# Re-homing attention-output operands and combination temporaries among the on-chip slots of the output-projection and second-norm stage

A Trainium2 kernel in Tile, reviewed for correctness before it was run.

## The reference

~~~python
import functools
import jax, jax.numpy as jnp
from jax import lax
import numpy as np
D_MODEL = 1024
BATCH = 1
SEQ = 1024
DEPTH = 1
DEC_BATCH = 8
DEC_SEQ = 1
PAST_LEN = 2048
PAGE_SIZE = 128
N_HEADS = 8
D_NOPE = 64
D_ROPE = 32
D_V = 64
Q_RANK = 384
KV_RANK = 256
ROPE_THETA = 10000.0
SM_SCALE = (D_NOPE + D_ROPE) ** -0.5
Q_BLOCK = 128
D_POOL = 512
POOL_WINDOWS = (2, 4, 8, 16)
N_POOL_GROUPS = len(POOL_WINDOWS)
POOL_GROUP = D_POOL // N_POOL_GROUPS
POOL_OUT_GROUP = D_MODEL // N_POOL_GROUPS
POOL_STATE = max(POOL_WINDOWS) - 1
D_FF = ((8 * D_MODEL // 3 + 255) // 256) * 256
IN_COLS = Q_RANK + KV_RANK + D_ROPE + D_POOL + 2 * D_MODEL
EPS = 1e-6
kernel_name = "mla_pool_parallel_gated_adaln_step"
def _rmsnorm(x, g):
    x32 = x.astype(jnp.float32)
    y = x32 * lax.rsqrt(jnp.mean(x32 * x32, axis=-1, keepdims=True) + EPS)
    return y.astype(x.dtype) * g
def _rope_cos_sin(pos):
    inv = 1.0 / (ROPE_THETA ** (jnp.arange(0, D_ROPE, 2, dtype=jnp.float32) / D_ROPE))
    ang = pos.astype(jnp.float32)[:, None] * inv[None, :]
    return jnp.cos(ang), jnp.sin(ang)
def _rope(x, cos, sin):
    x32 = x.astype(jnp.float32)
    x1, x2 = jnp.split(x32, 2, axis=-1)
    return jnp.concatenate([x1 * cos - x2 * sin, x2 * cos + x1 * sin], axis=-1).astype(x.dtype)
def _prompt_mla(q_nope, q_pe, c_kv, k_pe, w_uk, g_k_nope, w_uv):
    b, s = q_nope.shape[:2]
    nb = s // Q_BLOCK
    k_nope = _rmsnorm(jnp.einsum("bsr,rhd->bshd", c_kv, w_uk), g_k_nope)
    v = jnp.einsum("bsr,rhd->bshd", c_kv, w_uv)
    k_pos = jnp.arange(s)
    def block(args):
        qn, qp, start = args
        sc = (jnp.einsum("bqhd,bkhd->bhqk", qn, k_nope, preferred_element_type=jnp.float32)
              + jnp.einsum("bqhd,bkd->bhqk", qp, k_pe, preferred_element_type=jnp.float32)) * SM_SCALE
        q_pos = start + jnp.arange(Q_BLOCK)
        sc = jnp.where(k_pos[None, :] <= q_pos[:, None], sc, -jnp.inf)
        p = jax.nn.softmax(sc, axis=-1).astype(v.dtype)
        return jnp.einsum("bhqk,bkhd->bqhd", p, v)
    def to_blocks(t):
        return jnp.moveaxis(t.reshape(b, nb, Q_BLOCK, *t.shape[2:]), 1, 0)
    o = lax.map(block, (to_blocks(q_nope), to_blocks(q_pe), jnp.arange(nb) * Q_BLOCK))
    return jnp.moveaxis(o, 0, 1).reshape(b, s, N_HEADS, D_V)
def _sample_mla(q_nope, q_pe, c_kv, k_pe, cache_kv_latent, cache_k_rope, page_table, layer, w_uk, g_k_nope, w_uv):
    t = q_nope.shape[1]
    def one(args):
        pt, qn, qp, cn, kn = args
        lat = jnp.concatenate([cache_kv_latent[layer, pt].reshape(-1, KV_RANK), cn], axis=0)
        kpe = jnp.concatenate([cache_k_rope[layer, pt].reshape(-1, D_ROPE), kn], axis=0)
        past = lat.shape[0] - t
        k_nope = _rmsnorm(jnp.einsum("lr,rhd->lhd", lat, w_uk), g_k_nope)
        sc = (jnp.einsum("thd,lhd->htl", qn, k_nope, preferred_element_type=jnp.float32)
              + jnp.einsum("thd,ld->htl", qp, kpe, preferred_element_type=jnp.float32)) * SM_SCALE
        mask = jnp.arange(past + t)[None, :] <= past + jnp.arange(t)[:, None]
        p = jax.nn.softmax(jnp.where(mask, sc, -jnp.inf), axis=-1).astype(lat.dtype)
        o_lat = jnp.einsum("htl,lr->thr", p, lat)
        return jnp.einsum("thr,rhd->thd", o_lat, w_uv)
    return lax.map(one, (page_table, q_nope, q_pe, c_kv, k_pe))
def _multi_scale_pool(u_ext, pos0, n_out):
    b, l, _ = u_ext.shape
    u32 = u_ext.astype(jnp.float32)
    csz = jnp.concatenate([jnp.zeros((b, 1, D_POOL), jnp.float32), jnp.cumsum(u32, axis=1)], axis=1)
    i = jnp.arange(l - n_out, l)
    abs_pos = pos0 + i
    outs = []
    for g, w in enumerate(POOL_WINDOWS):
        cs = csz[:, :, g * POOL_GROUP:(g + 1) * POOL_GROUP]
        lo = jnp.maximum(i + 1 - w, 0)
        cnt = jnp.minimum(abs_pos + 1, w).astype(jnp.float32)
        outs.append((cs[:, i + 1] - cs[:, lo]) / cnt[None, :, None])
    mean = jnp.concatenate(outs, axis=-1)
    return (mean - u32[:, l - n_out:]).astype(u_ext.dtype)
def _layer(x, c, pos, attend, pool_prev, pool_pos0, w_ada, b_ada, g_norm1, w_in, g_q_lat, w_uq, g_kv_lat,
           g_q_nope, g_q_rope, g_k_rope, w_attn_o, w_pool, s_pool, w_out, g_norm2, w_gu, w_down):
    b, s, _ = x.shape
    mod = jax.nn.silu(c) @ w_ada + b_ada
    sh1, sc1, gt1, sh2, sc2, gt2 = jnp.split(mod[:, None, :], 6, axis=-1)
    h = _rmsnorm(x, g_norm1) * (1 + sc1) + sh1
    proj = h @ w_in
    idx = np.cumsum([Q_RANK, KV_RANK, D_ROPE, D_POOL, D_MODEL]).tolist()
    q_lat, c_kv, k_pe, u, gate_a, gate_b = jnp.split(proj, idx, axis=-1)
    q = jnp.einsum("bsr,rhd->bshd", _rmsnorm(q_lat, g_q_lat), w_uq)
    cos, sin = _rope_cos_sin(pos)
    q_nope = _rmsnorm(q[..., :D_NOPE], g_q_nope)
    q_pe = _rope(_rmsnorm(q[..., D_NOPE:], g_q_rope), cos[:, None, :], sin[:, None, :])
    c_kv = _rmsnorm(c_kv, g_kv_lat)
    k_pe = _rope(_rmsnorm(k_pe, g_k_rope), cos, sin)
    o = attend(q_nope, q_pe, c_kv, k_pe)
    a = jnp.einsum("bshd,hde->bse", o, w_attn_o)
    u_ext = jnp.concatenate([pool_prev, u], axis=1)
    d = _multi_scale_pool(u_ext, pool_pos0, s)
    bb = jnp.einsum("bsgc,gce->bsge", d.reshape(b, s, N_POOL_GROUPS, POOL_GROUP), w_pool).reshape(b, s, D_MODEL) * s_pool
    m = jax.nn.sigmoid(gate_a) * a + jax.nn.sigmoid(gate_b) * bb
    x = x + gt1 * (m @ w_out)
    h2 = _rmsnorm(x, g_norm2) * (1 + sc2) + sh2
    gg, up = jnp.split(h2 @ w_gu, 2, axis=-1)
    x = x + gt2 * ((jax.nn.silu(gg) * up) @ w_down)
    return x, c_kv, k_pe, u_ext[:, -POOL_STATE:]
def setup_inputs(seed: int = 0) -> dict:
    key = jax.random.key(seed)
    ks = iter(jax.random.split(key, 40))
    f32 = jnp.float32
    def nrm(shape, scale):
        return jax.random.normal(next(ks), shape, f32) * scale
    def gain(n):
        return 1.0 + 0.05 * jax.random.normal(next(ks), (DEPTH, n), f32)
    n_pages = PAST_LEN // PAGE_SIZE
    n_phys = (5 * DEC_BATCH * n_pages) // 4
    perm = jax.random.permutation(next(ks), n_phys)[: DEC_BATCH * n_pages]
    page_table = perm.reshape(DEC_BATCH, n_pages).astype(jnp.int32)
    return {
        "x_prompt": nrm((BATCH, SEQ, D_MODEL), 1.0),
        "x_sample": nrm((DEC_BATCH, DEC_SEQ, D_MODEL), 1.0),
        "cache_kv_latent": nrm((DEPTH, n_phys, PAGE_SIZE, KV_RANK), 1.0),
        "cache_k_rope": nrm((DEPTH, n_phys, PAGE_SIZE, D_ROPE), 1.0),
        "state_pool": nrm((DEPTH, DEC_BATCH, POOL_STATE, D_POOL), 1.0),
        "page_table": page_table,
        "c_prompt": nrm((BATCH, D_MODEL), 1.0),
        "c_sample": nrm((DEC_BATCH, D_MODEL), 1.0),
        "w_ada": nrm((DEPTH, D_MODEL, 6 * D_MODEL), D_MODEL ** -0.5),
        "b_ada": nrm((DEPTH, 6 * D_MODEL), 0.02),
        "g_norm1": gain(D_MODEL),
        "w_in": nrm((DEPTH, D_MODEL, IN_COLS), D_MODEL ** -0.5),
        "g_q_lat": gain(Q_RANK),
        "w_uq": nrm((DEPTH, Q_RANK, N_HEADS, D_NOPE + D_ROPE), Q_RANK ** -0.5),
        "g_kv_lat": gain(KV_RANK),
        "g_q_nope": gain(D_NOPE),
        "g_q_rope": gain(D_ROPE),
        "g_k_nope": gain(D_NOPE),
        "g_k_rope": gain(D_ROPE),
        "w_uk": nrm((DEPTH, KV_RANK, N_HEADS, D_NOPE), KV_RANK ** -0.5),
        "w_uv": nrm((DEPTH, KV_RANK, N_HEADS, D_V), KV_RANK ** -0.5),
        "w_attn_o": nrm((DEPTH, N_HEADS, D_V, D_MODEL), (N_HEADS * D_V) ** -0.5),
        "w_pool": nrm((DEPTH, N_POOL_GROUPS, POOL_GROUP, POOL_OUT_GROUP), POOL_GROUP ** -0.5),
        "s_pool": gain(D_MODEL),
        "w_out": nrm((DEPTH, D_MODEL, D_MODEL), D_MODEL ** -0.5),
        "g_norm2": gain(D_MODEL),
        "w_gu": nrm((DEPTH, D_MODEL, 2 * D_FF), D_MODEL ** -0.5),
        "w_down": nrm((DEPTH, D_FF, D_MODEL), D_FF ** -0.5),
    }
def reference(x_prompt, x_sample, cache_kv_latent, cache_k_rope, state_pool, page_table, c_prompt, c_sample,
              w_ada, b_ada, g_norm1, w_in, g_q_lat, w_uq, g_kv_lat, g_q_nope, g_q_rope, g_k_nope, g_k_rope,
              w_uk, w_uv, w_attn_o, w_pool, s_pool, w_out, g_norm2, w_gu, w_down):
    pos_p = jnp.arange(x_prompt.shape[1])
    pos_s = PAST_LEN + jnp.arange(x_sample.shape[1])
    yp, ys = x_prompt, x_sample
    lat_p, kr_p, pool_p, lat_s, kr_s, pool_s = [], [], [], [], [], []
    for l in range(DEPTH):
        shared = (w_ada[l], b_ada[l], g_norm1[l], w_in[l], g_q_lat[l], w_uq[l], g_kv_lat[l], g_q_nope[l],
                  g_q_rope[l], g_k_rope[l], w_attn_o[l], w_pool[l], s_pool[l], w_out[l], g_norm2[l],
                  w_gu[l], w_down[l])
        attend_p = functools.partial(_prompt_mla, w_uk=w_uk[l], g_k_nope=g_k_nope[l], w_uv=w_uv[l])
        attend_s = functools.partial(_sample_mla, cache_kv_latent=cache_kv_latent, cache_k_rope=cache_k_rope,
                                     page_table=page_table, layer=l, w_uk=w_uk[l], g_k_nope=g_k_nope[l],
                                     w_uv=w_uv[l])
        empty = jnp.zeros((yp.shape[0], 0, D_POOL), yp.dtype)
        yp, lp, kp, pp = _layer(yp, c_prompt, pos_p, attend_p, empty, 0, *shared)
        ys, lsm, ksm, psm = _layer(ys, c_sample, pos_s, attend_s, state_pool[l], PAST_LEN - POOL_STATE, *shared)
        lat_p.append(lp); kr_p.append(kp); pool_p.append(pp)
        lat_s.append(lsm); kr_s.append(ksm); pool_s.append(psm)
    return (yp, ys, jnp.stack(lat_p), jnp.stack(kr_p), jnp.stack(pool_p),
            jnp.stack(lat_s), jnp.stack(kr_s), jnp.stack(pool_s))
_drawn_inputs = setup_inputs
def setup_inputs(seed=0):
    import zlib
    import numpy as np
    out = dict(_drawn_inputs(seed))
    spreads = {}
    factors = {'cache_kv_latent': 4.802,
     'cache_k_rope': 8.0,
     'g_q_lat': 8.0,
     'g_q_nope': 8.0,
     'g_q_rope': 8.0,
     'g_k_nope': 8.0,
     's_pool': 3.064}
    for name, (base, spread) in spreads.items():
        noise = np.random.default_rng([zlib.crc32(name.encode()), seed]).standard_normal(out[name].shape)
        drawn = base * np.exp(spread * noise) if base else spread * noise
        out[name] = __import__('jax').numpy.asarray(drawn.astype(out[name].dtype))
    for name, factor in factors.items():
        out[name] = (out[name] * factor).astype(out[name].dtype)
    return out
~~~

## The kernel before

This version deadlocked:

~~~text
DeadlockException: Deadlock detected!
Tile wout_12022 (needed by I-12024, InstActivation from kernel.py::84) is waiting for a slot of tag 'w3' of pool 'W' (bufs=1); all of that tag's slots are held by wout_11840.
Tile wout_12115 (needed by I-12117, InstActivation from kernel.py::84) is waiting for a slot of tag 'w5' of pool 'W' (bufs=1); all of that tag's slots are held by wout_11929.
Tile fraw_12392 (needed by I-12393, InstDMACopy from kernel.py::1063) is waiting for a slot of tag 'fraw' (without tag= or offset=, a tile's tag is its name) of pool 'fw' (bufs=4); all of that tag's slots are held by fraw_12020, fraw_12113, fraw_12206, fraw_12299.
Tile sa2_12212 (needed by I-12214, InstDMACopy from kernel.py::942) is waiting for a slot of tag 'x4' of pool 'xo' (bufs=1); all of that tag's slots are held by gb2_11507.
Tile sa2_12305 (needed by I-12307, InstDMACopy from kernel.py::942) is waiting for a slot of tag 'x5' of pool 'xo' (bufs=1); all of that tag's slots are held by gb2_11511.
Tile sa2_12398 (needed by I-12400, InstDMACopy from kernel.py::942) is waiting for a slot of tag 'x6' of pool 'xo' (bufs=1); all of that tag's slots are held by gb2_11515.
Tile xr_12030 (needed by I-12031, InstDMACopy from kernel.py::1069) is waiting for a slot of tag 'xr' (without tag= or offset=, a tile's tag is its name) of pool 'xw' (bufs=2); all of that tag's slots are held by xr_11848, xr_11937.
[cut]
~~~

Parts that the change does not touch are left out, as marked.

~~~python
import numpy as np
from contextlib import ExitStack
import concourse.bacc as bacc
import concourse.bass as bass
import concourse.tile as tile
from concourse import mybir
from concourse.bass_utils import run_bass_kernel_spmd
F32 = mybir.dt.float32
F32R = mybir.dt.float32r
I32 = mybir.dt.int32
AF = mybir.ActivationFunctionType
ALU = mybir.AluOpType
AX = mybir.AxisListType
PSUM = bass.MemoryType.PSUM
DRAM = bass.MemoryType.DRAM
P = 128
DM = 1024
S = 1024
NB = 8
T = S + NB
C3 = T // 3
NCH = 3
H = 8
DN = 64
DR = 32
DH = DN + DR
QR = 384
KR = 256
NNAT = QR + KR + DR
DP = 512
FF = 2816
NF = FF // P
PAST = 2048
PG = 128
NPG = PAST // PG
NPHYS = 5 * NB * NPG // 4
EPS = 1e-6
SM = float(DH) ** -0.5
WINDOWS = (2, 4, 8, 16)
NEG = -1.0e30
T2 = T // 2
HC = T // 4
PUMP = (0,)
APUMP = (1,)
BATCHES = (3, 3, 2)
MB = max(BATCHES)
HB = 2
WNB = 3
WADA = 5
LATL = "vv"
GWL = 'p'
ADA = (0, 1, 1, 0)
ORD = 2
VL = "p"
HOLD = (None,) * 20
GAP = 0
WOE = 'pvppvppv'
PLW = (4, 8)
DLE = 'v'
KCE = 'p'
TKP, RPP, RPK = 1, 0, 0
PGB, LNB = 3, 4
PGN, RN = 2, 3
# ... lines 64 to 76 left out
class _K:
# ... lines 78 to 92 left out
    def weights(self, pool, src, kt, width, tag, eng="a", bufs=2, hbufs=None):
        nc = self.nc
        raw = pool.tile([P, kt, width], F32, name=tag + "_raw", tag=tag + "_raw", bufs=bufs)
        nc.sync.dma_start(raw, src)
        wh = pool.tile([P, kt, width], F32R, name=tag + "_hi", tag=tag + "_hi", bufs=hbufs or bufs)
        wl = pool.tile([P, kt, width], F32R, name=tag + "_lo", tag=tag + "_lo", bufs=hbufs or bufs)
# ... lines 99 to 103 left out
    def gate_weights(self, src, head=None):
        w = self.wts[self.nraw % 2].tile([P, 8, P], F32, name="wraw")
        self.nraw += 1
        x = self.nc.sync.dma_start(w, src)
        if head is not None:
            marks = self.group_dmas + self.head_dmas
            self.tc.add_manual_dep(x.ins, marks[head].ins.name,
# ... lines 111 to 113 left out
    def ada_unit(self, i, pool, psp, ptag, g=None, dst=None):
# ... lines 115 to 118 left out
        acc = psp.tile([P, 512], F32, name="ada_ps", tag=ptag)
# ... lines 120 to 125 left out
    def ada_pair(self, kt, pool, psp, hp):
        nc, I = self.nc, self.I
        acc = psp.tile([P, 512], F32, name="ada1", tag="tp")
        for n, i in enumerate((kt, 8 + kt)):
            if n:
                w = pool.tile([P, 8, P], F32, name="wada", bufs=WADA)
            else:
                w = hp.tile([P, T], F32, name=f"w{kt}", tag=f"hh{kt}")[:, :DM].rearrange("p (k m) -> p k m", k=8)
# ... lines 134 to 138 left out
        e = pool.tile([P, 2, P], F32, name="ada_e1", bufs=2)
# ... lines 140 to 151 left out
    def ada_sum(self, i, pool, acc, g, dst):
        nc = self.nc
        e = pool.tile([P, P], F32, name="ada_e", tag="ada_e", bufs=2)
# ... lines 155 to 170 left out
    def build(self):
        tc, nc, I, O = self.tc, self.nc, self.I, self.O
        with ExitStack() as ctx:
            const = ctx.enter_context(tc.tile_pool(name="const", bufs=1))
            dram = ctx.enter_context(tc.tile_pool(name="dram", bufs=1, space=DRAM))
            self.dram = dram
            def ld(name, shape, dt=F32):
                t = const.tile(shape, dt, name="c_" + name)
# ... lines 179 to 181 left out
            self.ident, self.bada, self.gvec, self.esel = (
                const.tile(list(I[n].shape), F32, name="c_" + n) for n in ("ident", "bada", "gvec", "esel"))
            self.eps = const.tile([P, 1], F32, name="eps")
            nc.vector.memset(self.eps, EPS)
            self.sT = const.tile([P, 8, 32], F32, name="sT")
            nc.vector.memset(self.sT, 0.0)
            nc.scalar.activation(self.sT[:, :, 0:9], cT, AF.Silu)
            self.mod = const.tile([P, 48, 9], F32, name="mod")
            self.a1 = const.tile([P, 8, 9], F32, name="a1")
            self.a2 = const.tile([P, 8, 9], F32, name="a2")
            self.ones = const.tile([P, P], F32, name="ones")
            nc.vector.memset(self.ones, 1.0)
            self.sga_d = dram.tile([8, P, T], F32, name="sga_d")
            self.gB_d = dram.tile([8, P, T], F32, name="gB_d")
            self.B_d = dram.tile([8, P, T], F32, name="B_d")
            self.nat_d = dram.tile([H, P, 8, 256], F32, name="nat_d")
            self.qs_d = dram.tile([NB, H, DH], F32, name="qs_d")
            self.ks_d = dram.tile([NB, H, DH], F32, name="ks_d")
            self.lat_s_d = dram.tile([NB, KR], F32, name="lat_s_d")
            self.o_d = dram.tile([4, P, T], F32, name="o_d")
            with ExitStack() as c:
                hp = c.enter_context(tc.tile_pool(name="hp", bufs=1, side="right"))
# ... lines 204 to 212 left out
    def front(self, hp, outer):
        tc, nc, I, O = self.tc, self.nc, self.I, self.O
        xs = [hp.tile([P, T], F32, name=f"x{kt}", tag=f"hl{kt}") for kt in range(8)]
        with ExitStack() as c:
            pst = c.enter_context(tc.tile_pool(name="ps1t", bufs=2, space=PSUM))
            self.ps = c.enter_context(tc.tile_pool(name="ps1", bufs=6, space=PSUM))
            wnp = c.enter_context(tc.tile_pool(name="wnp", bufs=1))
            self.wnh = wnp.tile([P, 8, NNAT], F32R, name="wnh")
            self.wnl = wnp.tile([P, 8, NNAT], F32R, name="wnl")
            wqp = c.enter_context(tc.tile_pool(name="wqp", bufs=1))
            gp = c.enter_context(tc.tile_pool(name="gtab", bufs=1))
            wkh = wqp.tile([P, 2, 2, 512], F32R, name="wkh")
            wkl = wqp.tile([P, 2, 2, 512], F32R, name="wkl")
            wqh = wqp.tile([P, 3, 768], F32R, name="wqh")
            wql = wqp.tile([P, 3, 768], F32R, name="wql")
            with tc.tile_pool(name="xp", bufs=1) as xp:
                tot = xp.tile([P, T], F32, name="rstd")
                for kt in range(8):
# ... lines 231 to 236 left out
                    else:
                        sq = xp.tile([P, T], F32, name="sq", bufs=2)
# ... lines 239 to 241 left out
                for kt in range(8):
                    self.ada_pair(kt, xp, pst, hp)
                    raw = xp.tile([P, NNAT], F32, name="wnraw", bufs=WNB)
# ... lines 245 to 247 left out
                sp = self.ps.tile([P, 16], F32, name="n1", tag="mm")
# ... lines 249 to 251 left out
                rs = xp.tile([P, 9], F32, name="rs1")
# ... lines 253 to 257 left out
                for i in range(NCH):
                    rb = self.ps.tile([P, 512], F32, name="rb", tag="mm")
# ... lines 260 to 267 left out
                h8 = xp.tile([P, 8, NB], F32, name="h8")
# ... lines 269 to 271 left out
                for kt in range(8):
                    h, sh = xp.tile([P, S], F32, name="h", bufs=HB), self.mod[:, kt, 8:9]
                    nc.vector.scalar_tensor_tensor(h, xs[kt][:, NB:], self.a1[:, kt, 8:9], rstd[:, NB:], op0=ALU.mult,
                                                   op1=ALU.mult)
                    hh = hp.tile([P, T], F32R, name="hh", tag=f"hh{kt}")
                    hl = hp.tile([P, T], F32R, name="hl", tag=f"hl{kt}")
# ... lines 278 to 293 left out
                gains = gp.tile([P, 832], F32, name="gains")
                rt = gp.tile([P, 9, 32], F32, name="rt")
# ... lines 296 to 298 left out
                for k in range(3):
                    raw = xp.tile([P, 768], F32, name="wqraw", tag="wada", bufs=WADA)
                    nc.sync.dma_start(raw, I["w_uq"][k * P:(k + 1) * P])
                    self.split(wqh[:, k], wql[:, k], raw, "a", "p")
                for i, nm in enumerate(("w_uk", "w_uv")):
                    for k in range(2):
                        raw = xp.tile([P, 512], F32, name="wkraw", tag="wada", bufs=WADA)
                        nc.sync.dma_start(raw, I[nm][k * P:(k + 1) * P])
                        self.split(wkh[:, i, k], wkl[:, i, k], raw, "a", "p")
            self.wts = [outer.enter_context(tc.tile_pool(name="wtp0", bufs=1, side="right"))]
            self.natural(c, pst, gains, tabs, first, wqh, wql, wkh, wkl)
    def pair(self):
        return [self.ps.tile([P, 512], F32, name=n, tag="mm") for n in ("pa", "pb")]
# ... lines 312 to 316 left out
    def tables(self, pool, gains, rt):
        nc, I = self.nc, self.I
        gqn, gqr, gkn, gkr = gains[:, 640:704], gains[:, 704:736], gains[:, 736:800], gains[:, 800:832]
        gqk = pool.tile([P, DN], F32, name="gqk")
# ... lines 321 to 323 left out
        for nm, g in (("q", gqr), ("k", gkr)):
            cc = pool.tile([P, 9, 32], F32, name="cc" + nm)
            ss = pool.tile([P, 9, 32], F32, name="ss" + nm)
# ... lines 327 to 334 left out
    def natural(self, c, pst, gains, tabs, first, wqh, wql, wkh, wkl):
        tc, nc, I, O = self.tc, self.nc, self.I, self.O
        sm = c.enter_context(tc.tile_pool(name="qsm", bufs=4))
        npool = c.enter_context(tc.tile_pool(name="nat", bufs=2))
        wk = c.enter_context(tc.tile_pool(name="qwk", bufs=2))
        gql, gkv = gains[:, 0:384], gains[:, 384:640]
        gqk, (ccq, ssq_t, cck, ssk_t) = tabs
        def norms(tt, pa, pb):
            samp = tt == 8
            ss = sm.tile([P, 3], F32, name="ss")
            junk = wk.tile([P, 768], F32, name="junk", tag="junk", bufs=1)
# ... lines 346 to 348 left out
            rs = sm.tile([P, 3], F32, name="rs")
            nc.scalar.activation(rs, ss, AF.Sqrt, bias=self.eps)
            nc.vector.reciprocal(rs, rs)
            ql = wk.tile([P, QR], F32, name="ql", bufs=3)
            nc.vector.scalar_tensor_tensor(ql, pa[:, :384], rs[:, 0:1], gql, op0=ALU.mult, op1=ALU.mult)
            ck = wk.tile([P, KR], F32, name="ck", bufs=3)
            nc.vector.scalar_tensor_tensor(ck, pb[:, :256], rs[:, 1:2], gkv, op0=ALU.mult, op1=ALU.mult)
            krx = sm.tile([P, DR], F32, name="krx")
            nc.vector.tensor_scalar(krx, pb[:, 256:288], rs[:, 2:3], None, ALU.mult)
            kr = sm.tile([P, DR], F32, name="kr")
            krt = sm.tile([P, DR], F32, name="krt")
# ... lines 360 to 368 left out
        def heads(tt, ql, ck, kr):
            samp = tt == 8
            qTh = wk.tile([P, 3, P], F32R, name="qTh")
            qTl = wk.tile([P, 3, P], F32R, name="qTl")
            cTh = wk.tile([P, 2, P], F32R, name="cTh")
            cTl = wk.tile([P, 2, P], F32R, name="cTl")
            tq = pst.tile([P, 3, P], F32, name="tq", tag="tp")
# ... lines 376 to 378 left out
            tcn = pst.tile([P, 2, P], F32, name="tcn", tag="tp")
# ... lines 380 to 382 left out
            out = npool.tile([P, H, 256], F32, name="nat")
            qd, kd, vd = out[:, :, 0:DH], out[:, :, DH:2 * DH], out[:, :, 2 * DH:256]
            sq = wk.tile([P, H, DH], F32, name="sqq", tag="junk", bufs=1)
            pqs = []
            for half in range(2):
                pq = self.ps.tile([P, 512], F32, name="pq", tag="mm")[:, :384]
# ... lines 389 to 394 left out
            ss = sm.tile([P, 24], F32, name="sq16")
            nc.vector.tensor_reduce(ss[:, 0:8], sq[:, :, 0:DN], axis=AX.X, op=ALU.add)
            nc.vector.tensor_reduce(ss[:, 8:16], sq[:, :, DN:DH], axis=AX.X, op=ALU.add)
            pk = self.ps.tile([P, 512], F32, name="pk", tag="mm")
            for k in range(2):
                _mm3(nc, pk, cTh[:, k], cTl[:, k], wkh[:, 0, k], wkl[:, 0, k], k == 0, k == 1)
            junk2 = wk.tile([P, 768], F32, name="junk2", tag="junk", bufs=1)
# ... lines 402 to 404 left out
            rq = sm.tile([P, 24], F32, name="rs16")
# ... lines 406 to 409 left out
            qx = npool.tile([P, H, DR], F32, name="qx", bufs=1)
            qxt = npool.tile([P, H, DR], F32, name="qxt", bufs=1)
# ... lines 412 to 423 left out
            else:
                pv = self.ps.tile([P, 512], F32, name="pv", tag="mm")
# ... lines 426 to 443 left out
    def gate_pools(self, c):
        tc = self.tc
        self.wts.append(c.enter_context(tc.tile_pool(name="wtp1", bufs=1, side="right")))
        wt = c.enter_context(tc.tile_pool(name="wtp", bufs=2, side="right"))
        self.nraw = self.nproj = 0
        gp = c.enter_context(tc.tile_pool(name="gp", bufs=1, side="right"))
        ev = c.enter_context(tc.tile_pool(name="ev", bufs=1, side="right"))
        ps = c.enter_context(tc.tile_pool(name="psg", bufs=2, space=PSUM))
        return gp, wt, ev, ps
    def proj(self, wpool, ps, src, tag="wt", head=None):
        nc = self.nc
        with _Urgent(self.tc, self.mark):
            raw = self.gate_weights(src, head)
            wh, wl = (self.wts[self.nproj % 2].tile([P, 8, P], F32R, name=tag + n) for n in ("_hi", "_lo"))
            self.nproj += 1
            self.split(wh, wl, raw, "a", GWL)
        for i in range(NCH):
            cs = slice(i * C3, (i + 1) * C3)
            acc = ps.tile([P, 512], F32, name="pj", tag="pj")[:, :C3]
# ... lines 463 to 465 left out
    def gates(self, gp, wt, ev, ps):
        tc, nc, I, O = self.tc, self.nc, self.I, self.O
        stT = gp.tile([P, 4, NB, 15], F32, name="stT")
        nc.sync.dma_start(stT, I["stT"])
        icnt = gp.tile([P, 4, 16], F32, name="icnt")
# ... lines 471 to 480 left out
        def gate_a(j):
            for i, cs, acc in self.proj(wt, ps, I["win_t"][4 + j], head=HOLD[1 + j + j // 2]):
                sa = ev.tile([P, C3], F32, name="sb", bufs=3)
# ... lines 484 to 488 left out
        for g in range(4):
            w = WINDOWS[g]
            u = ev.tile([P, T], F32, name="u")
# ... lines 492 to 497 left out
            so = ev.tile([P, NB, 15], F32, name="so")
# ... lines 499 to 503 left out
            while sh < w:
                b = ev.tile([P, T], F32, name="win", bufs=2)[:, NB:]
# ... lines 506 to 509 left out
            d = ev.tile([P, T], F32, name="d", tag="win", bufs=2)
# ... lines 511 to 514 left out
            st = ev.tile([P, NB], F32, name="st")
# ... lines 516 to 518 left out
            dh = ev.tile([P, T], F32R, name="dh")
            dl = ev.tile([P, T], F32R, name="dl")
# ... lines 521 to 523 left out
            for j in (2 * g, 2 * g + 1):
                wh, wl = self.weights(wt, I["wpool_t"][j], 1, P, "wpl", "a", bufs=2)
                for i in range(NCH):
                    cs = slice(i * C3, (i + 1) * C3)
                    pb = ps.tile([P, 512], F32, name="pj", tag="pj")[:, :C3]
                    _mm3(nc, pb, wh[:, 0], wl[:, 0], dh[:, cs], dl[:, cs], True, True)
                    bt = ev.tile([P, C3], F32, name="bt", bufs=2)
# ... lines 531 to 540 left out
        for j in range(8):
            for i, cs, acc in self.proj(wt, ps, I["win_t"][12 + j], head=HOLD[12 + j]):
                bt = ev.tile([P, C3], F32, name="bt", bufs=2)
                self.dma(bt, self.B_d[j][:, cs])
                sb = ev.tile([P, C3], F32, name="sb", bufs=3)
# ... lines 546 to 553 left out
    def attention(self):
        tc, nc, I, O = self.tc, self.nc, self.I, self.O
        with ExitStack() as c:
            wk = c.enter_context(tc.tile_pool(name="awk", bufs=2))
            sm = c.enter_context(tc.tile_pool(name="asm", bufs=4))
            c.enter_context(tc.tile_pool(name="gap", bufs=1)).tile([P, GAP], F32, name="gap") if GAP else None
            hd = c.enter_context(tc.tile_pool(name="ahd", bufs=2))
            pst = c.enter_context(tc.tile_pool(name="psat", bufs=2, space=PSUM))
            psv = c.enter_context(tc.tile_pool(name="psav", bufs=1, space=PSUM))
            psc = c.enter_context(tc.tile_pool(name="psc", bufs=3, space=PSUM))
            mask = wk.tile([P, 512], F32, name="mask", bufs=1)
            nc.sync.dma_start(mask, I["mask"])
            heads, self.head_dmas = {}, []
            def prep(h):
                nat = hd.tile([P, 8, 256], F32, name="natr", bufs=1)
                self.head_dmas.append(nc.sync.dma_start(nat, self.nat_d[h]))
                qk = [hd.tile([DH, S], F32R, name=n) for n in ("qh", "ql", "kh", "kl")]
                for n, c0 in enumerate((0, DH)):
                    for q4 in range(2):
                        tp = pst.tile([P, 512], F32, name="tp", tag="tp")
# ... lines 574 to 577 left out
                v = wk.tile([P, 8, 2, DN], F32R, name="v")
                self.split(v[:, :, 0], v[:, :, 1], nat[:, :, 2 * DH:256], "a", VL)
                heads[h] = (*qk, v)
            def scores(h, G):
                qh, ql, kh, kl, v = heads[h]
                pn = wk.tile([P, 2, S], F32, name="pn")
                for i in range(2):
                    qb = 2 * G + i
                    L = (qb + 1) * P
                    qs = slice(qb * P, qb * P + P)
                    mx = sm.tile([P, 6], F32, name="mx")
                    scs = []
                    for n, k0 in enumerate(range(0, L, 512)):
                        k1 = min(L, k0 + 512)
                        sc = psc.tile([P, 512], F32, name="sc", tag="sc")[:, :k1 - k0]
# ... lines 593 to 608 left out
            def values(h, G, pn):
                v = heads[h][4]
                nk = 2 * G + 2
                av = psv.tile([P, 512], F32, name="av", tag="av")
                def flip(kp):
                    tp = pst.tile([P, 2, 256], F32, name="tpp", tag="tp")
                    pTh = wk.tile([P, 2, 256], F32R, name="pTh")
                    pTl = wk.tile([P, 2, 256], F32R, name="pTl")
# ... lines 617 to 630 left out
                def mult(kp, pTh, pTl):
                    for s in range(2):
                        kb = 2 * kp + s
                        q0 = P if (kp == G and s == 1) else 0
                        vt = v[:, kb].rearrange("p a d -> p (a d)")
                        nc.tensor.matmul(av[:, q0:256], vt, pTh[:, s, q0:], start=(kb == 0), stop=False)
# ... lines 637 to 644 left out
                ot = wk.tile([DN, 256], F32, name="ot")
# ... lines 646 to 650 left out
            for h in range(H):
                for G in range(4):
                    if h == 0 and G == 0:
                        prep(0)
                    pn = scores(h, G)
                    if G == 2 and h + 1 < H:
                        prep(h + 1)
                    if pend:
# ... lines 659 to 662 left out
    def decode(self):
        tc, nc, I = self.tc, self.nc, self.I
        with ExitStack() as c:
            self.ap = c.enter_context(tc.tile_pool(name="dp", bufs=1))
            self.pg = c.enter_context(tc.tile_pool(name="dpg", bufs=2))
            self.sm = c.enter_context(tc.tile_pool(name="dsm", bufs=2))
            self.ak = c.enter_context(tc.tile_pool(name="dk", bufs=1))
            self.wk = c.enter_context(tc.tile_pool(name="dwk", bufs=2))
            self.psk = c.enter_context(tc.tile_pool(name="psk", bufs=3, space=PSUM))
            self.ps = c.enter_context(tc.tile_pool(name="psd", bufs=2, space=PSUM))
            self.psa = c.enter_context(tc.tile_pool(name="psda", bufs=1, space=PSUM))
# ... lines 674 to 699 left out
    def decode_setup(self):
# ... lines 701 to 703 left out
        qs = self.pg.tile([NB, H, DH], F32, name="qs", tag="ln", bufs=LNB)
        nc.sync.dma_start(qs, self.qs_d)
        ks = self.pg.tile([NB, H, DH], F32, name="ks", tag="ln", bufs=LNB)
        nc.sync.dma_start(ks, self.ks_d)
        self.pt = ap.tile([1, 2, NB * NPG], I32, name="pt")
        nc.sync.dma_start(self.pt, I["ptab"])
        nc.vector.tensor_scalar(self.pt, self.pt, 0, NPHYS - 1, ALU.max, ALU.min)
        self.wuh = self.ak.tile([P, 2, 528], F32R, name="wuh")
        self.wul = self.ak.tile([P, 2, 528], F32R, name="wul")
        raws = []
        for k in range(2):
            raw = self.wk.tile([P, 512], F32, name="wuraw", tag="dsq")
# ... lines 716 to 719 left out
        tq = ps.tile([P, 512], F32, name="tqr", tag="d")
        for h in range(H):
            nc.tensor.transpose(tq[:DR, h * NB:(h + 1) * NB], qs[:, h, DN:DH], self.ident[:NB, :NB])
        self.qr = self.ak.tile([P, NB, 4, H], F32, name="qr")
# ... lines 724 to 727 left out
        qc = self.pg.tile([NB, 512], F32, name="qc", tag="ln", bufs=LNB)
        nc.vector.tensor_copy(qc.rearrange("p (h d) -> p h d", d=DN), qs[:, :, 0:DN])
        tq = ps.tile([P, 512], F32, name="tqn", tag="d")
        for j in range(4):
            nc.tensor.transpose(tq[:, j * NB:(j + 1) * NB], qc[:, j * P:(j + 1) * P], self.ident[:NB, :NB])
        qT = sm.tile([P, 4, 2, NB], F32, name="qT")
# ... lines 734 to 737 left out
        wT = self.pg.tile([P, 4, KR], F32, name="wT", tag="pg", bufs=PGB)
        for j in range(4):
            tw = ps.tile([P, 512], F32, name="tw", tag="d")
# ... lines 741 to 743 left out
        qa = ps.tile([P, 2, 4, 2 * NB], F32, name="qap", tag="d")
# ... lines 745 to 748 left out
        qf = self.pg.tile([P, NB, 2, H], F32, name="qf", tag="ln", bufs=LNB)
        for k in range(2):
            nc.vector.tensor_copy(qf[:, :, k], qa[:, k].rearrange("p j (i b) -> p b (j i)", b=NB))
        self.qah = self.ak.tile([P, NB, 2, H], F32R, name="qah")
        self.qal = self.ak.tile([P, NB, 2, H], F32R, name="qal")
        self.split(self.qah, self.qal, qf, "a")
        pr = self.pg.tile([NB, H, DH], F32, name="pr", tag="ln", bufs=LNB)
        nc.vector.tensor_tensor(pr, qs, ks, op=ALU.mult)
        ss = sm.tile([NB, H], F32, name="ssel")
        nc.vector.tensor_reduce(ss, pr, axis=AX.X, op=ALU.add)
        bd = sm.tile([NB, NB, H], F32, name="bd")
        nc.vector.tensor_tensor(bd, ss.unsqueeze(1).to_broadcast([NB, NB, H]),
                                self.ident[:NB, :NB].unsqueeze(2).to_broadcast([NB, NB, H]), op=ALU.mult)
        t = ps.tile([P, 512], F32, name="ssp", tag="d")
        nc.tensor.matmul(t[:1, :64], self.ones[:NB, :1], bd.rearrange("p a b -> p (a b)"), start=True, stop=True)
        self.sself = ap.tile([1, NB, H], F32, name="sself")
        nc.scalar.activation(self.sself.rearrange("p a b -> p (a b)"), t[:1, :64], AF.Copy)
        self.oL = ap.tile([P, 2, NB, H], F32, name="oL")
    def page_ids(self, ids):
# ... lines 768 to 770 left out
        if len(self.page_dmas) >= 8:
            for x in ins:
                self.tc.add_manual_dep(x.ins, self.page_dmas[-8].ins.name,
                                       mybir.DependencyInfo(mybir.DependencyClass.NoSync,
                                                            mybir.DependencyReason.DATA), reason="page order")
        return regs
    def load_pages(self, dst, src, regs):
        for i, r in enumerate(regs):
            self.page_dmas.append(self.nc.sync.dma_start(dst[:, i], src[bass.ds(r, 1)].rearrange("o p c -> p (o c)")))
    def page_group(self, b, t4):
# ... lines 781 to 786 left out
        if t4 == 0 and b == self.first_of[b]:
            self.nr = wk.tile([P, 2, MB, NPG, H], F32, name="nr")
            self.ssq = wk.tile([P, MB, NPG, H], F32, name="ssq")
        pg = self.pg.tile([P, 4, 288], F32, name="pg", bufs=PGB)
# ... lines 791 to 796 left out
        kc = wk.tile([P, 4, DR], F32, name="kc")
        self.hi(KCE, kc, pg[:, :, KR:288])
        lat = []
        for i in range(0, 4, 2):
            lh = wk.tile([P, 2, KR], F32R, name="lh", bufs=4)
            ll = wk.tile([P, 2, KR], F32R, name="ll", bufs=4)
            self.split(lh, ll, pg[:, i:i + 2, 0:KR], "a", LATL[i // 2])
            lat.append((lh, ll))
        return (b, t4, kc, lat, self.nr, self.ssq)
    def group_scores(self, b, t4, kc, lat, nr, ssq):
        nc, wk, ps = self.nc, self.wk, self.ps
        j = b - self.first_of[b]
        def turn():
            tk = ps.tile([P, 512], F32, name="tk", tag="d")
            nc.tensor.transpose(tk[:, :P], kc.rearrange("p a b -> p (a b)"), self.ident)
            krT = wk.tile([P, P], F32, name="krT")
# ... lines 813 to 815 left out
        for i in range(4):
# ... lines 817 to 822 left out
            sq = wk.tile([P, 2, 4, DN], F32, name="dsq")
            for half, (m0, n, o) in enumerate(((0, 256, 0), (c0, 264, ck))):
                kn = self.psk.tile([P, 512], F32, name="kn", tag="kn")
# ... lines 826 to 832 left out
    def ropes(self, keep):
        nc = self.nc
        while len(self.turned) > keep:
            krT, b, nr, j, t4 = self.turned.pop(0)
            rp = self.ps.tile([P, 512], F32, name="rp", tag="d")
            nc.tensor.matmul(rp[:, :32], krT, self.qr[:, b].rearrange("p a b -> p (a b)"), start=True, stop=True)
            nc.vector.tensor_copy(nr[:, 1, j, t4 * 4:t4 * 4 + 4].rearrange("p a b -> p (a b)"), rp[:, :32])
    def decode_batch(self, f, m, nr, ssq):
# ... lines 841 to 846 left out
        S = ap.tile([P, MB, NPG + 1, H], F32, name="S")[:, :m]
# ... lines 848 to 852 left out
        C = m * H
        mx = sm.tile([P, 32], F32, name="dmx")
        nc.vector.tensor_reduce(mx[:, :C].rearrange("p (a b) -> p a b", b=H), S.rearrange("p a t b -> p a b t"),
                                axis=AX.X, op=ALU.max)
        tm = ps.tile([P, 512], F32, name="tm", tag="d")
        nc.tensor.transpose(tm[:C, :P], mx[:, :C], self.ident)
        m1 = sm.tile([32, 1], F32, name="m1")
        nc.vector.tensor_reduce(m1[:C], tm[:C, :P], axis=AX.X, op=ALU.max)
        dg = sm.tile([32, 32], F32, name="dg")
        nc.vector.tensor_scalar(dg[:C, :C], self.ident[:C, :C], m1[:C], None, ALU.mult)
        mb = ps.tile([P, 512], F32, name="mb", tag="d")
# ... lines 864 to 868 left out
        acc = self.psa.tile([P, 512], F32, name="dacc", tag="da")
        W = KR + 1
        regs = []
        def rnd(t):
            ln = self.pg.tile([P, MB, W], F32, name="ln", bufs=LNB)
# ... lines 874 to 881 left out
        def last():
            for j in range(m):
                ls = sm.tile([1, W], F32, name="lats", bufs=1)
# ... lines 885 to 888 left out
            tp = ps.tile([P, 512], F32, name="dtp", tag="d")
            tv = tp[:, :16 * m].rearrange("p (k j h) -> p k j h", k=2, j=m)
            for j in range(m):
                rr = sm.tile([NB, 1], F32, name="drr")
                nc.vector.reciprocal(rr, acc[32 * j:32 * j + 8, KR:W])
                ol = sm.tile([NB, KR], F32, name="dol")
# ... lines 895 to 897 left out
            nc.vector.tensor_copy(self.oL[:, :, f:f + m, :], tv)
        return [(lambda t=t: rnd(t)) for t in range(NPG)] + [last]
    def decode_out(self):
        nc, I, ps, wk = self.nc, self.I, self.ps, self.wk
        wuv = self.pg.tile([P, 2, 512], F32, name="wuv", tag="pg", bufs=PGB)
        nc.sync.dma_start(wuv, I["w_uv"].rearrange("(k p) c -> p k c", p=P))
        o = ps.tile([P, 4, NB], F32, name="dout", tag="d")
# ... lines 905 to 909 left out
        os = self.sm.tile([P, 4, NB], F32, name="dos")
        nc.vector.tensor_copy(os, o)
        nc.sync.dma_start(self.o_d[:, :, 0:NB].rearrange("a p c -> p a c"), os)
    def back(self, c):
        tc, nc, I, O = self.tc, self.nc, self.I, self.O
        M = c.enter_context(tc.tile_pool(name="M", bufs=1, side="right"))
        self.W = c.enter_context(tc.tile_pool(name="W", bufs=1))
        fw = self.fw = c.enter_context(tc.tile_pool(name="fw", bufs=4))
        self.sp = c.enter_context(tc.tile_pool(name="sp", bufs=1))
        self.x1_d = self.dram.tile([8, P, T], F32, name="x1_d")
        self.cmb_d = self.dram.tile([7, NF // 2, P, 2, HC], F32, name="cmb_d")
        self.ws_d = self.dram.tile([4, 4, P, NF // 2, P], F32, name="ws_d")
        m = self.m = lambda tag, name, dt=F32: M.tile([P, T2], dt, name=name, tag=tag)
        seg = self.seg = lambda ap, i: two(ap)[:, :, i * HC:(i + 1) * HC]
        with ExitStack() as r:
            pm = r.enter_context(tc.tile_pool(name="pm", bufs=2, space=PSUM))
            ps = r.enter_context(tc.tile_pool(name="psb", bufs=3, space=PSUM))
            xo = r.enter_context(tc.tile_pool(name="xo", bufs=1))
            xw = r.enter_context(tc.tile_pool(name="xw", bufs=2))
            os = [[None] * 4, [None] * 4]
            six = [m(f"c1_{8 + j}", "six") for j in range(8)]
            wl = [[m(f"c1_{24 + 2 * n + q}", "wl", F32R) for q in range(2)] for n in range(2)]
            sa, gb = [{}, {}], [{}, {}]
            mh, ml = [[], []], [[], []]
            def heads(k, i):
                ot = m(f"c1_{22 + i}" if k == 3 else f"c1_{16 + 2 * k + i}", "ot")
                nc.sync.dma_start(two(ot), seg(self.o_d[k], i))
                os[i][k] = [m(f"c0_{24 + 2 * i + n}" if k == 3 else f"c{i}_{2 * k + n}", "os", F32R) for n in range(2)]
                self.split(*os[i][k], ot, "a")
            def gates_in(i, j):
                sa[i][j] = xo.tile([P, T2], F32, name="sa2", tag=f"x{j}") if i else m(f"c1_{16 + j}", "sa2")
                gb[i][j] = m(f"c0_{16 + j}", "gb2") if i else xo.tile([P, T2], F32, name="gb2", tag=f"x{j}")
                nc.sync.dma_start(two(sa[i][j]), seg(self.sga_d[j], i))
                nc.sync.dma_start(two(gb[i][j]), seg(self.gB_d[j], i))
            def wo(j, n):
                raw = m(f"c0_{16 + j % 3}", "wo_raw")[:, :512].rearrange("p (k m) -> p k m", k=4)
                nc.sync.dma_start(raw, I["wo_t"][j])
                w = [m(f"c0_{19 + 2 * (j % 2) + z}", "wo", F32R)[:, :n * P].rearrange("p (k m) -> p k m", k=n)
                     for z in range(2)]
                self.split(*w, raw[:, 0:n], "a")
                return raw, w
            last = lambda j: [z[j // 4].rearrange("p (j n) -> p j n", n=T2 // 4)[:, j % 4, :P] for z in wl]
            def mix(i, j, t):
                nc.gpsimd.tensor_tensor(t, gb[i][j], t, op=ALU.add)
# ... lines 954 to 956 left out
            def rest(j):
                t = self.sp.tile([P, T2], F32, name="mt", tag=f"s{j % 4}")
                for h in range(2):
                    cs = slice(h * HC, (h + 1) * HC)
                    acc = pm.tile([P, 512], F32, name="pm", tag="pm")[:, :HC]
                    _mm3(nc, acc, *last(j), os[1][3][0][:, cs], os[1][3][1][:, cs], True, True)
                    nc.vector.tensor_tensor(t[:, cs], acc, six[j][:, cs], op=ALU.add)
                nc.vector.scalar_tensor_tensor(t, sa[1][j], 1.0, t, op0=ALU.add, op1=ALU.mult)
# ... lines 965 to 968 left out
            for j in range(8):
                raw, w = wo(j, 3)
                self.split(*last(j), raw[:, 3], "a")
                for h in range(2):
                    cs = slice(h * HC, (h + 1) * HC)
                    acc = pm.tile([P, 512], F32, name="pm", tag="pm")[:, :HC]
                    for k in range(3):
                        _mm3(nc, acc, w[0][:, k], w[1][:, k], os[1][k][0][:, cs], os[1][k][1][:, cs], k == 0, k == 2)
                    nc.scalar.activation(six[j][:, cs], acc, AF.Copy)
            for i in range(2):
# ... lines 979 to 984 left out
            onesr = xw.tile([P, P], F32R, name="onesr", bufs=1)
            nc.scalar.activation(onesr, self.ones, AF.Copy)
            for j in range(8):
                raw, w = wo(j, 4)
                acc = ps.tile([P, 2, 512], F32, name="pj", tag="mm")[:, :, :HC]
                for h in range(2):
                    cs = slice(h * HC, (h + 1) * HC)
                    for k in range(4):
                        _mm3(nc, acc[:, h], w[0][:, k], w[1][:, k], os[0][k][0][:, cs], os[0][k][1][:, cs], k == 0,
                             k == 3)
                t = self.sp.tile([P, T2], F32, name="mt", tag=f"s{j % 4}")
                nc.vector.scalar_tensor_tensor(two(t), two(sa[0][j]), 1.0, acc, op0=ALU.add, op1=ALU.mult)
                mix(0, j, t)
            def norm(i, x1, st, cm, tiles):
                rs = xw.tile([P, T2], F32, name="rstd2", bufs=1)
# ... lines 1000 to 1002 left out
                def act(j):
                    x = x1[j]
                    nc.vector.tensor_tensor(x, x, rs, op=ALU.mult)
                    if i == 0:
                        ts = xw.tile([P, NB], F32, name="gas")
# ... lines 1008 to 1011 left out
                def put(o, q, src):
                    self.split(cm[o][0][q // 2][:, q % 2], cm[o][1][q // 2][:, q % 2], src, "a")
                n1, n2 = slice(0, HC), slice(HC, T2)
                for o in range(2):
                    for q in range(4):
# ... lines 1017 to 1019 left out
                tm = tiles()
                for r2 in range(2):
                    for q in range(2):
                        b11, b21 = x1[4 * r2 + 2 * q], x1[4 * r2 + 2 * q + 1]
                        t1, t2, t3, t4 = (z[:, q * HC:(q + 1) * HC] for z in tm[r2])
                        nc.vector.tensor_tensor(t1, b11[:, n2], b11[:, n1], op=ALU.subtract)
                        nc.gpsimd.tensor_tensor(t3, b21[:, n2], b11[:, n2], op=ALU.subtract)
# ... lines 1027 to 1029 left out
                for o, k in ((2, 1), (3, 2), (4, 0), (5, None), (6, 3)):
                    for r2 in range(2):
# ... lines 1032 to 1034 left out
                        else:
                            self.split(cm[o][0][r2], cm[o][1][r2], tm[r2][k].rearrange("p (q n) -> p q n", q=2), "a")
                        yield
            def weights(f):
                raws = []
                for n in range(2):
                    raw = fw.tile([P, 8, P], F32, name="fraw")
                    nc.sync.dma_start(raw, I["wgu_t"][n * NF + f])
                    raws.append(raw)
                return self.left(raws[0][:, 0::2], raws[0][:, 1::2], raws[1][:, 0::2], raws[1][:, 1::2], 4)
            temps = lambda: [[self.sp.tile([P, T2], F32, name="tcm", tag=f"s{k}") for k in range(4)],
                             [xw.tile([P, T2], F32, name="tcm", tag=t) for t in ("sqh", "sqh", "sql", "sql")]]
            self.comb, todo = [], iter(())
            for i in range(2):
                st = ps.tile([P, 2, 512], F32, name="st2", tag="mm")[:, :, :HC]
                x1 = [xo.tile([P, T2], F32, name="x1b", tag=f"x{j}") if i else m(f"c1_{16 + j}", "x1a")
                      for j in range(8)]
                sqs = []
                def stat(j):
                    for h in range(2):
# ... lines 1055 to 1057 left out
                        else:
                            for n in range(2):
                                nc.tensor.matmul(st[:, h], onesr, sqs[j][n][:, cs], start=(j == 0 and n == 0), stop=False)
                for j in range(8):
                    raw = fw.tile([P, 8, P], F32, name="fraw")
                    nc.sync.dma_start(raw, I["wout_t"][j])
                    wh, wlo = (self.W.tile([P, 8, P], F32R, name="wout", tag=f"w{3 + 2 * (j % 2) + n}") for n in range(2))
# ... lines 1065 to 1067 left out
                    xr = xw.tile([P, T2], F32, name="xr")
                    nc.sync.dma_start(two(xr), seg(I["xT"][j], i))
                    acc = ps.tile([P, 2, 512], F32, name="pj", tag="mm")[:, :, :HC]
# ... lines 1071 to 1078 left out
                    if i == 0:
                        t = xw.tile([P, NB], F32, name="gas")
# ... lines 1081 to 1083 left out
                    sq = xw.tile([P, T2], F32, name="sq2", bufs=1)
# ... lines 1085 to 1087 left out
                    else:
                        sqs.append([xw.tile([P, T2], F32R, name=z, tag=z) for z in ("sqh", "sql")])
# ... lines 1090 to 1097 left out
                self.comb.append(self.combos(i))
                todo = norm(i, x1, st, self.comb[i], temps)
            first = weights(0)
            for _ in todo:
                pass
        self.feed_forward(c, gt2, weights, first)
    def combos(self, i):
        return [[[self.m(f"c{i}_{14 * r + 2 * o + hl}", "cmb", F32R).rearrange("p (q n) -> p q n", q=2)
                  for r in range(2)] for hl in range(2)] for o in range(7)]
    def sums(self, s, a11, a12, a21, a22):
# ... lines 1108 to 1112 left out
    def left(self, a11, a12, a21, a22, n):
        s = [self.sp.tile([P, T2], F32, name="scm", tag=f"s{k}")[:, :n * P].rearrange("p (k m) -> p k m", k=n)
# ... lines 1115 to 1117 left out
        for o, src in enumerate((a11, a12, s[1], s[2], s[0], s[3], a22)):
            w = self.W.tile([P, 8, P], F32R, name="wst", tag=f"w{o}")
            self.split(w[:, 0:n], w[:, 4:4 + n], src, "a")
            out.append((w[:, 0:n], w[:, 4:4 + n]))
        return out
    def feed_forward(self, c, gt2, weights, w):
        tc, nc, I, O = self.tc, self.nc, self.I, self.O
        ps = c.enter_context(tc.tile_pool(name="psf", bufs=8, space=PSUM))
        bank = lambda name: ps.tile([P, 512], F32, name=name, tag="f")
        def mm(acc, sh, sl, mh, ml, first, last, more):
            kw = dict(skip_group_check=True) if more else {}
            nc.tensor.matmul(acc, sh, mh, start=first and not more, stop=False, **kw)
            nc.tensor.matmul(acc, sh, ml, start=False, stop=False, **kw)
            nc.tensor.matmul(acc, sl, mh, start=False, stop=last, **kw)
        with tc.tile_pool(name="ffe", bufs=2) as ev:
            t = lambda name: ev.tile([P, HC], F32, name=name)
            units = [(j, p0, n) for j in range(4) for p0, n in ((0, 4), (4, 4), (8, 3))]
            st, b12 = [None, None], [None, None]
            for f in range(NF):
# ... lines 1137 to 1143 left out
                if f % 2 == 0:
                    st = [ev.tile([P, 7, HC], F32, name="stg", tag=f"stg{i}", bufs=1) for i in range(2)]
                    b12 = [ev.tile([P, HC], F32, name="b12", tag=f"b12{i}", bufs=1) for i in range(2)]
# ... lines 1147 to 1190 left out
                elif units:
                    j, p0, n = units.pop(0)
                    raws = []
                    for k in range(2):
                        raw = self.fw.tile([P, 8, P], F32, name="fraw")
# ... lines 1196 to 1198 left out
                    s = ev.tile([P, 4, 4, P], F32, name="dsum", bufs=1)
# ... lines 1200 to 1203 left out
        xp = c.enter_context(tc.tile_pool(name="xp2", bufs=1))
        xs = []
        for j in range(8):
            x = xp.tile([P, T], F32, name="xacc", tag=f"xa{j}")
            nc.sync.dma_start(x, self.x1_d[j])
            xs.append(x)
        smp = xp.tile([P, 8, NB], F32, name="smp")
        nc.vector.memset(smp, 0.0)
        def add(mt, i, h, acc, final):
            c0 = h * T2 + i * HC
            s0 = NB if c0 == 0 else 0
            x = xs[mt][:, c0 + s0:c0 + HC]
# ... lines 1216 to 1227 left out
        for n, (o, s, blk, dm, h, new, final) in enumerate((
# ... lines 1229 to 1232 left out
            for q in range(NP):
                z = self.sp.tile([P, T2], F32, name="cml", tag=f"s{q % 4}")
# ... lines 1235 to 1238 left out
            for j in range(4):
                ws = []
                for p0, k in ((0, 6), (6, 5)):
                    raw = self.fw.tile([P, 8, P], F32, name="fraw")[:, :k]
                    src = self.ws_d[s, j] if blk is None else I["wdn_t"][j + 4 * blk[0]][blk[1]]
                    nc.sync.dma_start(raw, src[:, p0:p0 + k])
                    hl = [self.W.tile([P, 8, P], F32R, name="wdn", tag=f"w{(2 * nw + z) % 6}")[:, :k] for z in range(2)]
# ... lines 1246 to 1255 left out
    def gate_late(self, i, pool, bank):
        nc = self.nc
        w = self.fw.tile([P, 8, P], F32, name="fraw")
# ... lines 1259 to 1265 left out
def _tables():
# ... lines 1267 to 1279 left out
    mask[:, 512 - P:] = np.where(np.arange(P)[None, :] <= np.arange(P)[:, None], f(0), f(NEG))
    return {"ropet": ropet, "icnt": icnt, "mask": mask, "esel": esel.reshape(P, 9), "ident": np.eye(P, dtype=f)}
def _coltiles(w):
    k, n = w.shape
    return w.reshape(k // P, P, n // P, P).transpose(2, 1, 0, 3)
def _layout(inp):
    a = {k: np.asarray(v) for k, v in inp.items()}
    x = np.concatenate([a["x_sample"][:, 0], a["x_prompt"][0]], 0)
    cc = np.concatenate([a["c_sample"], a["c_prompt"]], 0)
    vec = lambda v: v.reshape(-1, P).T
    w_in = a["w_in"][0]
    lat = a["cache_kv_latent"][0]
# ... lines 1292 to 1317 left out
    d.update(_tables())
    return {k: np.ascontiguousarray(v) for k, v in d.items()}
_OUT = {
    "yT": [8, P, T],
# ... lines 1322 to 1328 left out
def _program(arrays):
    nc = bacc.Bacc("TRN2", target_bir_lowering=False, num_devices=1)
    I = {k: nc.dram_tensor(k, v.shape, mybir.dt.from_np(v.dtype), kind="ExternalInput").ap() for k, v in arrays.items()}
    O = {k: nc.dram_tensor("o_" + k, s, F32, kind="ExternalOutput").ap() for k, s in _OUT.items()}
    with tile.TileContext(nc, schedule_with_timeline_sim=True) as tc:
        _K(tc, I, O).build()
    return nc
def kernel(**inputs):
    arrays = _layout(inputs)
# ... lines 1338 to 1340 left out
    y = o["yT"].reshape(DM, T).T
    return (np.ascontiguousarray(y[NB:])[None],
            np.ascontiguousarray(y[:NB])[:, None],
            o["lat_p"][None, None],
# ... lines 1345 to 1350 left out
~~~

## The change

The back stage runs the attention output projection, the gate mix, the `w_out` projection and the second norm over two token segments, within a nearly full SBUF. The change moves segment 0's split attention outputs for the first three head pairs out of the `c0_*` slots into the `w0`..`w2` slots of the weight pool, which are idle until the first feed-forward weights arrive. It also gives segment 0's combination temporaries the `c1_24`..`c1_27` slots, so they no longer share `sqh`/`sql` with segment 1's square sums. The arithmetic stays the same.

~~~diff
--- before.py
+++ after.py
@@ -933,9 +933,13 @@
             mh, ml = [[], []], [[], []]
             def heads(k, i):
                 ot = m(f"c1_{22 + i}" if k == 3 else f"c1_{16 + 2 * k + i}", "ot")
                 nc.sync.dma_start(two(ot), seg(self.o_d[k], i))
-                os[i][k] = [m(f"c0_{24 + 2 * i + n}" if k == 3 else f"c{i}_{2 * k + n}", "os", F32R) for n in range(2)]
+                if i == 0 and k < 3:
+                    z = self.W.tile([P, 2, T2], F32R, name="os", tag=f"w{k}")
+                    os[i][k] = [z[:, 0], z[:, 1]]
+                else:
+                    os[i][k] = [m(f"c0_{24 + 2 * i + n}" if k == 3 else f"c1_{2 * k + n}", "os", F32R) for n in range(2)]
                 self.split(*os[i][k], ot, "a")
             def gates_in(i, j):
                 sa[i][j] = xo.tile([P, T2], F32, name="sa2", tag=f"x{j}") if i else m(f"c1_{16 + j}", "sa2")
                 gb[i][j] = m(f"c0_{16 + j}", "gb2") if i else xo.tile([P, T2], F32, name="gb2", tag=f"x{j}")
@@ -1016,9 +1020,9 @@
                     for q in range(4):
                         act(2 * q + o)
                         put(o, q, x1[2 * q + o][:, n1])
                         yield
-                tm = tiles()
+                tm = tiles(i)
                 for r2 in range(2):
                     for q in range(2):
                         b11, b21 = x1[4 * r2 + 2 * q], x1[4 * r2 + 2 * q + 1]
                         t1, t2, t3, t4 = (z[:, q * HC:(q + 1) * HC] for z in tm[r2])
@@ -1041,10 +1045,13 @@
                     raw = fw.tile([P, 8, P], F32, name="fraw")
                     nc.sync.dma_start(raw, I["wgu_t"][n * NF + f])
                     raws.append(raw)
                 return self.left(raws[0][:, 0::2], raws[0][:, 1::2], raws[1][:, 0::2], raws[1][:, 1::2], 4)
-            temps = lambda: [[self.sp.tile([P, T2], F32, name="tcm", tag=f"s{k}") for k in range(4)],
-                             [xw.tile([P, T2], F32, name="tcm", tag=t) for t in ("sqh", "sqh", "sql", "sql")]]
+            def temps(i):
+                s = [self.sp.tile([P, T2], F32, name="tcm", tag=f"s{k}") for k in range(4)]
+                if i == 0:
+                    return [s, [m(f"c1_{24 + k}", "tcm") for k in range(4)]]
+                return [s, [xw.tile([P, T2], F32, name="tcm", tag=t) for t in ("sqh", "sqh", "sql", "sql")]]
             self.comb, todo = [], iter(())
             for i in range(2):
                 st = ps.tile([P, 2, 512], F32, name="st2", tag="mm")[:, :, :HC]
                 x1 = [xo.tile([P, T2], F32, name="x1b", tag=f"x{j}") if i else m(f"c1_{16 + j}", "x1a")
~~~

## The check

The check is the build for the chip, then a run in the instruction-level simulator with its race detector on. The run must end, and the outputs must be finite and agree with the reference within bounds. The ways it can end:

A. it passes
B. a data race: two accesses to the same memory (SBUF, PSUM or DRAM) that nothing orders, a PSUM bank conflict among them
C. a semaphore race: a wait that different increments can meet, or an increment or clear that is not ordered with a wait and can change what the wait sees
D. deadlock or hang: instructions wait on each other for ever, whether the build finds the cycle, the simulator stops, or the run times out
E. NaN or inf turns up in an output or on the way
F. wrong values: finite, but they differ from the reference by more than the check allows
G. a read of memory that was never written or still holds another tile's data, or an access out of bounds
H. the build refuses the kernel: no space, an operand or instruction that the hardware rules do not allow, or a check of the builder such as low-precision accumulation
I. the chip stops the program with an error

## The review, before the run

**The old cycle.** In the report, `sa2` is blocked on `x4`, `x5` and `x6`, held by segment 0's `gb2`. `x0`..`x3` do not appear. So four `mt` tiles got through `mix`'s gate add and then kept `s0`..`s3`. That fits their splits into `mh[0]`/`ml[0]` waiting for `c0_*` slots. The old `os[0]` held `c0_0`..`c0_5` until the j=7 projection, which itself needed a free `s{j%4}`. Moving `os[0][k<3]` out of `c0` breaks that cycle. `os[0][3]` and `os[1][3]` sit in `c0_24`..`c0_27`. The tags of `mh`/`ml` are in hidden lines, so this is inferred.

**New use of `w0`..`w2`.** `wout` uses `w{3 + 2 * (j % 2) + n}`, that is `w3`..`w6`. The next visible writer of `w0`..`w2` is `left()` through `first = weights(0)`, after both segments' loops. The last reads of `os[0]` are the `wo(j, 4)` matmuls, long before. One tile serves both halves and is released after all its readers, so there is no cycle.

**Shape and dtype.** `z` is `[P, 2, 516]` F32R. `z[:, 0]` and `z[:, 1]` are contiguous `[P, 516]` views. `split` already takes such slices (`wqh[:, k]`). Later `[:, cs]` covers 0..257 and 258..515. Every element is written before it is read.

**Segment 1 operands.** `c1_{2 * k + n}` equals the old expression for i=1. The branch `i == 0 and k < 3` leaves k=3 unchanged.

**Temporaries in `c1_24`..`c1_27`.** The earlier owner is `wl`, last read through `last(j)` in `rest(j)`. Segment 1's `w_out` loop needs the mixes made from `rest`, so all eight `rest` calls precede it, and `norm(0)` runs after segment 0. The next owner is `combos(1)` at 14r+2o+hl = 24..27 (r=1, o=5,6), first written in `norm(1)`. If `norm(0)` is drained before `todo` is replaced, ownership runs `wl` → `tcm` → `cmb` in code order. Each `tcm` is F32 with 516 columns, and q=0,1 write all of it.

**Python scoping.** `tiles(i)` uses `norm`'s own argument, not the outer loop variable. `temps(1)` keeps the `sqh`/`sql` pairs, free once segment 1's statistics are done. `sp` order is `rest`, `tcm(0)`, `scm`, `tcm(1)`, and none of these waits on a later one.

**Other slots.** `gb2` for segment 1 takes `c0_16`..`c0_23` after `wo_raw`/`wo`. `sa2` takes `x{j}` after `gb2` of segment 0, and `x1b` follows `sa2`. `x1a` follows `sa2` in `c1_16`..`c1_23`. No cycle is found.

**PSUM.** `pm` takes 2 banks and `psb` 3 × 2 banks, eight in all, unchanged. `st2` holds one `mm` slot and leaves two for accumulators.

**Space.** A shared tag takes its largest tile, so `w0`..`w2` grow from 4096 to 4128 bytes, 96 bytes in all. Estimate with 2080 bytes per padded T2 tile: M 116480, xo 16640, W 28768, fw 16384, sp 8320, xw about 17216, constants about 5000. That is about 208.8 kB against about 212,800 bytes (the Trainium skill's SBUF page gives about 208 KiB usable). The feed-forward pool is also close, but 96 bytes should not decide it.

**Ordering and numerics.** All new accesses go through tracked tiles, so Tile supplies the semaphores and no manual wait changes. The products and split precision are the same as before.

**Least trust.** The `norm(0)` generator being stepped inside segment 1's loop, and the hidden `mh`/`ml` tags. The deadlocked version never ran that far, so a second slot cycle or an undrained generator could still sit there. The visible lines show neither.

Chances: A 64%, B 2%, C 1%, D 15%, E 2%, F 8%, G 2%, H 5%, I 1%.

Forecast: A

## The result

The version passed the check. It also gave the right result on a Trainium2 chip.

## Why

**What the two results decide.** The earlier version deadlocked at build. This version built, passed the simulator check and gave the right result on the chip. The two versions differ only in where segment 0's `os` pairs for `k < 3` and the second four of segment 0's `tcm` tiles live, and each of those `os` pairs is now one tile. No run has only one of the two edits, so their separate effects are not run.

**The old cycle.** The tile numbers place the report in segment 0's `w_out` loop. `wout_11840` is on `w3` and `wout_11929` on `w5`, which are trips 0 and 1. The `fraw` numbers then step by 93 from 12020 in trip 2 to the waiter 12392 in trip 6. The two `xr` slots are held by trips 0 and 1. So no `w_out` trip had finished, which fits mixes that were not complete.

The `sa2` waiters on `x4`..`x6` are segment 1's, created in trips 4 to 6. They come later in code than the holders, segment 0's `gb2`. Those are read in `mix(0, j, t)`, so `mix(0, 4, t)` had not released `x4`.

A chain that fits, in code order:
- The old `os[0]` took `c0_0`..`c0_5` first, and every `wo(j, 4)` trip up to 7 reads it.
- Early trips put `t` in `s{j % 4}`, and `mix` then needs slots for `mh`/`ml`.
- If those slots lie in `c0_0`..`c0_5`, they wait for the earlier holder `os[0]`.
- Trip 4's `t` then waits for `s0`, held by trip 0's `t`.
- Trips 4, 5 and 6 fill the three `psb` slots, so trip 7's matmuls, the last readers of `os[0]`, never start.

The tags of `mh`/`ml` are in lines left out, so this step is inferred.

**`os` in `w0`..`w2`.** `wout` uses `w{3 + 2 * (j % 2) + n}`, that is `w3`..`w6`. The next printed writer of `w0`..`w2` is `first = weights(0)`, after both segments' loops. The last readers of `os[0]` are in the earlier `wo(j, 4)` loop, so the later owner waits on work that does not need it.

The pair is one tile, `z = self.W.tile([P, 2, T2], F32R, name="os", tag=f"w{k}")`. Two separate tiles on the one tag would have broken it. `W` has `bufs=1`, so the low part would wait for the high part, whose readers come after the low part is made. That variant is not run.

**`tcm` in `c1_24`..`c1_27`.** The earlier owner in the printed lines is `wl`, read through `last(j)` in `rest(j)`. The later owner is `combos(1)`, written in `norm(1)`. `m(f"c1_{24 + k}", "tcm")` gives the four live tiles four tags. One tag with `bufs=1` used twice would make the second wait for the first, while the combinations need both. The old form could repeat `sqh` and `sql` because `xw` has `bufs=2`. Where `rest` is called and where `norm(0)` is stepped are left out; the passing build shows that the order works.

**Space.** Each of `w0`..`w2` grows from 4096 to 4128 bytes per partition, 96 in all. The build accepted it.

**Numbers.** `split` fills both halves of `z`. The products still read `os[0][k][0]` and `os[0][k][1]`, so the arithmetic is unchanged.

**Not settled.** The evidence does not show whether the `temps(i)` edit was needed to end the deadlock or only loosens the sharing of `sqh`/`sql` between the segments.

## On a chip

A simulator pass does not show by itself that the matmuls written with `start=first and not more` find the hidden PSUM written-bits as they expect on the chip. The Trainium skill's "PSUM — Partial Sum Buffer" page says that these bits persist between kernels and that a mistake there gives wrong numbers without an error. Here the chip run shown was also right, which covers that run only.

## The review in hindsight

The forecast was right. The deciding step was following each re-homed tag through its owners in code order: `wout` stays on `w3`..`w6`, and "The next visible writer of `w0`..`w2` is `left()` through `first = weights(0)`". The same walk for `c1_24`..`c1_27` gave `wl`, then `tcm`, then `cmb`. The conditions it rested on, such as a drained `norm(0)`, were stated as conditions.

Two steps were looser than they read. "`x0`..`x3` do not appear. So four `mt` tiles got through" draws on absence from a list marked as cut. The words "the j=7 projection, which itself needed a free `s{j%4}`" skip a link: those matmuls need one of the three `psb` slots, and the evacuation into `s{j % 4}` is what frees it. The review also did not count the tile numbers, which place the stalled `sa2` loads in trips 4 to 6 of segment 0's `w_out` loop. None of these points changed the forecast.

## What to carry to other kernels

When tiles move to other tags to break a slot deadlock, list each tag's owners in code order. Check that every earlier owner's last reader can run without the later owner. On a tag with `bufs=1`, two tiles cannot be live together: give them separate tags, more buffers or one joint tile, as `z` is here. Count the PSUM slots between a loop's matmuls and their evacuation as well, since a full accumulator pool can keep the last reader of an SBUF tile from running.
